# A change to a kernel

A Trainium2 kernel in raw Bass. Each change is traced through the code before it is run; then its result is given, and at the end why.

## The inputs

From the reference program:

~~~python
D_MODEL = 1024
BATCH = 1
SEQ = 2048
DEPTH = 1
PLE_DIM = 256
HG_HEADS = 8
HG_KEY = 128
HG_VAL = 128
HG_KWIDTH = HG_HEADS * HG_KEY
HG_WIDTH = HG_HEADS * HG_VAL
HG_CHUNK = 64
S5_GROUP = 16
S5_WIDTH = 512
S5_GROUPS = S5_WIDTH // S5_GROUP
S5_STATE = 64
DT_MIN = 0.001
DT_MAX = 0.1
NORM_EPS = 1e-6
IN_SIZES = (HG_KWIDTH, HG_KWIDTH, HG_WIDTH, HG_WIDTH, S5_WIDTH, S5_WIDTH, D_MODEL, D_MODEL)
IN_COLS = HG_KWIDTH * 2 + HG_WIDTH * 2 + S5_WIDTH * 2 + D_MODEL * 2
kernel_name = "hybrid_hgrn2_s5_gated_block"
_drawn_inputs = setup_inputs
def setup_inputs(seed: int = 0) -> dict:
    key = jax.random.key(seed)
    ks = jax.random.split(key, 24)
    n = lambda k, shape, scale: jax.random.normal(k, shape, jnp.float32) * scale
    L, G, N, C = DEPTH, S5_GROUPS, S5_STATE, S5_GROUP
    a_im_base = jnp.pi * jnp.arange(N, dtype=jnp.float32)
    return {
        "x": n(ks[0], (BATCH, SEQ, D_MODEL), 1.0),
        "p": n(ks[1], (DEPTH, BATCH, SEQ, PLE_DIM), 1.0),
        "norm_g": 1.0 + n(ks[2], (L, D_MODEL), 0.02),
        "w_in": n(ks[3], (L, D_MODEL, IN_COLS), D_MODEL ** -0.5),
        "hg_lb": n(ks[4], (DEPTH + 1, HG_KWIDTH), 0.1),
        "hg_norm_g": 1.0 + n(ks[5], (L, HG_WIDTH), 0.02),
        "w_o_hg": n(ks[6], (L, HG_WIDTH, D_MODEL), HG_WIDTH ** -0.5),
        "s5_a_re": -0.5 + n(ks[7], (L, G, N), 0.01),
        "s5_a_im": a_im_base[None, None, :] + n(ks[8], (L, G, N), 0.01),
        "s5_log_dt": jax.random.uniform(ks[9], (L, G), jnp.float32, math.log(DT_MIN), math.log(DT_MAX)),
        "s5_b_re": n(ks[10], (L, G, N, C), (2.0 * C) ** -0.5),
        "s5_b_im": n(ks[11], (L, G, N, C), (2.0 * C) ** -0.5),
        "s5_c_re": n(ks[12], (L, G, C, N), N ** -0.5),
        "s5_c_im": n(ks[13], (L, G, C, N), N ** -0.5),
        "s5_d": n(ks[14], (L, G, C), 1.0),
        "w_glu": n(ks[15], (L, S5_WIDTH, 2 * S5_WIDTH), S5_WIDTH ** -0.5),
        "b_glu": n(ks[16], (L, 2 * S5_WIDTH), 0.01),
        "w_o_s5": n(ks[17], (L, S5_WIDTH, D_MODEL), S5_WIDTH ** -0.5),
        "w_out": n(ks[18], (L, D_MODEL, D_MODEL), D_MODEL ** -0.5),
        "ple_norm_g": 1.0 + n(ks[19], (L, D_MODEL), 0.02),
        "w_ple": n(ks[20], (L, PLE_DIM, D_MODEL), PLE_DIM ** -0.5),
        "w_ple_gate": n(ks[21], (L, D_MODEL, D_MODEL), D_MODEL ** -0.5),
        "final_norm_g": 1.0 + n(ks[22], (D_MODEL,), 0.02),
    }
def setup_inputs(seed=0):
    import zlib
    import numpy as np
    out = dict(_drawn_inputs(seed))
    spreads = {}
    factors = {'norm_g': 4.389,
     'hg_norm_g': 60.724,
     's5_a_re': 64.0,
     's5_a_im': 52.616,
     's5_log_dt': 53.472,
     's5_b_re': 64.0,
     's5_b_im': 64.0,
     's5_c_re': 64.0,
     's5_c_im': 64.0,
     'b_glu': 168.24,
     'ple_norm_g': 200.0,
     'final_norm_g': 22.472,
     'p': 3.542,
     'w_ple': 3.544,
     'w_ple_gate': 5.042}
    for name, (base, spread) in spreads.items():
        noise = np.random.default_rng([zlib.crc32(name.encode()), seed]).standard_normal(out[name].shape)
        drawn = base * np.exp(spread * noise) if base else spread * noise
        out[name] = __import__('jax').numpy.asarray(drawn.astype(out[name].dtype))
    for name, factor in factors.items():
        out[name] = (out[name] * factor).astype(out[name].dtype)
    return out
~~~

## The kernel

This version passes the check below. Parts that the changes do not touch are left out, as marked.

~~~python
from contextlib import ExitStack
import concourse.bass as bass
from concourse import mybir
F32 = mybir.dt.float32
F32R = mybir.dt.float32r
U32 = mybir.dt.uint32
ALU = mybir.AluOpType
ACT = mybir.ActivationFunctionType
ds = bass.ds
P = 128
SEQ = 2048
D = 1024
KT = D // P
TT = 512
NT = SEQ // TT
HEADS = 8
CH = 64
NCH = TT // CH
NPAIR = TT // P
EPS = 1e-6
S5W = 512
S5KT = S5W // P
# ... lines 23 to 25 left out
GC = 16
NS = 64
SC = 8
NCK = SEQ // SC
# ... lines 30 to 32 left out
QB, FB, IB, GB = 0, 8, 16, 24
UB, ZB, HB, SB = 32, 36, 40, 48
class Bufs:
    keep = None
    def __init__(self, nc, tag):
        self.nc, self.tag, self.stack, self.nums = nc, tag, ExitStack(), []
    def __enter__(self):
        self.stack.__enter__()
        return self
    def __exit__(self, *a):
        return self.stack.__exit__(*a)
    def sb(self, name, shape, dt=F32):
        return self.stack.enter_context(self.nc.sbuf_tensor(f"{self.tag}_{name}", shape, dt))
    def ps(self, name, shape=(P, TT)):
        return self.stack.enter_context(self.nc.psum_tensor(f"{self.tag}_{name}", list(shape), F32))
    def sem(self, name):
        s = self.stack.enter_context(self.nc.semaphore(f"{self.tag}_{name}"))
        self.nums.append(s.num)
        return s
    def pool_dma_sem(self, name):
        return self.keep.enter_context(self.nc.semaphore(f"{self.tag}_{name}"))
    def clear(self):
        nums = sorted(self.nums)
        starts = [n for n in nums if n - 1 not in nums]
        ends = [n for n in nums if n + 1 not in nums]
        for lo, hi in zip(starts, ends):
            self.nc.gpsimd.sem_clear(range(lo, hi + 1))
        self.nc.all_engine_barrier()
    def block(self):
        self.stack.callback(self.clear)
        return self.stack.enter_context(self.nc.Block())
def split_matmuls(pe, out, w_hi, w_lo, u_hi, u_lo, first, last):
    pe.matmul(out, w_hi, u_hi, start=first, stop=False)
    pe.matmul(out, w_hi, u_lo, start=False, stop=False)
    return pe.matmul(out, w_lo, u_hi, start=False, stop=last)
def prefetch(sp, c, blocks):
    for half, src in enumerate(blocks):
        dst = c["raw"][:, half]
        if len(src.shape) == 4:
            dst, src = dst.rearrange("p (b k) c -> p b k c", b=src.shape[0]), src.rearrange("b p k c -> p b k c")
        sp.dma_start(dst, src).then_inc(c["prefetched"][half], 16)
def prefetched(sp, c, number, raw_in):
# ... lines 75 to 206 stand in the diff
        qe = m.sb("qe", [P, NPAIR, 3, CH])
        ke = m.sb("ke", [P, NPAIR, 3, CH])
# ... lines 209 to 221 left out
        pf, pg, pi, pq = (m.ps(n) for n in ("pf", "pg", "pi", "pq"))
        pk, pv, psc, po = (m.ps(n) for n in ("pk", "pv", "psc", "po"))
        raw_in = [m.sem(f"raw_in{i}") for i in range(2)]
        w_hi_done, w_lo_done, proj_done = m.sem("w_hi"), m.sem("w_lo"), m.sem("proj")
        turned, kv_done, o_done, ms_done = (m.sem(n) for n in ("turned", "kv", "o", "ms"))
        sigf, sigg, iv_done, lf_done = (m.sem(n) for n in ("sigf", "sigg", "ivc", "lfd"))
        coef_done, e2_done, e1_done = m.sem("coefd"), m.sem("e2"), m.sem("e1")
        ivn_done, osq_done, ln_done, rstd_done = (m.sem(n) for n in ("ivn", "osqd", "ln", "rstdd"))
        ken_done, masked, states, sg_done = (m.sem(n) for n in ("kend", "masked", "states", "sgd"))
        lfin_done, scan_done, arg_done, d_done = (m.sem(n) for n in ("lfin", "scan", "arg", "d"))
        ke_done, qe_done, yn_done, y_done = (m.sem(n) for n in ("ked", "qed", "yn", "yd"))
        k_near_done, k_far_done, q_near_done, q_far_done = (m.sem(n) for n in ("knear", "kfar", "qnear", "qfar"))
# ... lines 234 to 240 stand in the diff
                head(h, False, False)
# ... lines 242 to 259 stand in the diff
                for t in range(NT - 1 if last else NT):
# ... lines 261 to 274 stand in the diff
                    ins = split_matmuls(pe, out[:], w_hi[:, kind, k], w_lo[:, kind, k], u_hi[:, k, at], u_lo[:, k, at],
                                        k == 0, k == KT - 1)
                ins.then_inc(proj_done, 1)
            def turn(s, first):
# ... lines 279 to 281 left out
                for p in range(NPAIR):
                    at = slice(p * P, (p + 1) * P)
                    pe.transpose(pk[:, at], ke[:, p, 1:3].rearrange("p a j -> p (a j)"), c["ident"][:]).then_inc(turned, 1)
                pe.wait_ge(iv_done, s + 1)
                for p in range(NPAIR):
                    at = slice(p * P, (p + 1) * P)
                    pe.transpose(pv[:, at], iv[:, at], c["ident"][:]).then_inc(turned, 1)
# ... lines 289 to 338 left out
            attend(STEPS - 1, False)
            mean_square(STEPS - 1)
# ... lines 341 to 347 stand in the diff
                act.activation(ivn[:].rearrange("p a n -> p (a n)"), pv[:], ACT.Copy).then_inc(ivn_done, 1)
            def scale_states(s, new_head):
                for p in range(1 if new_head else 0, NPAIR):
                    act.wait_ge(g_done, s * NPAIR + p)
                    act.activation(S[:, p], G[:, (p + 1) % 2], ACT.Copy, scale=coef[:, 2 * p:2 * p + 1]).then_inc(states, 1)
            def norm(s, first):
# ... lines 354 to 356 left out
                act.activation(osq[:], po[:], ACT.Square).then_inc(osq_done, 1)
                act.wait_ge(osq_done, s + 1)
                act.activation(osq_hi[:], osq[:], ACT.Copy).then_inc(osq_hi_done, 1)
                act.wait_ge(ms_done, s + 1)
                act.activation(osq[:], psc[:], ACT.Ln, scale=1.0 / P, bias=c["eps"][:]).then_inc(ln_done, 1)
                act.wait_ge(ln_done, s + 1)
                act.activation(osq[:], osq[:], ACT.Exp, scale=-0.5).then_inc(rstd_done, 1)
            def head(h, first, last):
                for t in range(NT):
# ... lines 366 to 384 left out
                    act.activation(lf[:], lf[:], ACT.Ln).then_inc(lf_done, 1)
# ... lines 386 to 388 left out
                    act.activation(coef[:], coef[:], ACT.Exp).then_inc(coef_done, 1)
                    act.wait_ge(d_done, n + 1)
                    act.activation(b[:], lf[:], ACT.Exp, scale=-1.0).then_inc(e2_done, 1)
                    act.activation(lf[:], lf[:], ACT.Exp).then_inc(e1_done, 1)
                    act.wait_ge(proj_done, n * 4 + 3)
                    act.activation(iv[:], pi[:], ACT.Copy).then_inc(iv_done, 1)
                    if split:
                        round_weights(h + 1, 2)
                    if recur:
                        norm(n - 1, first and t == 1)
# ... lines 399 to 406 stand in the diff
            norm(STEPS - 1, False)
        @block.vector
        def _(dve):
            mids = b[:].rearrange("p (n j) -> p n j", j=CH)[:, :, CH // 2 - 1:CH // 2]
            ends = b[:].rearrange("p (n j) -> p n j", j=CH)[:, :, CH - 1:CH]
            chunks = lambda x: x[:].rearrange("p (n j) -> p n j", j=CH)
            half = lambda x, i: x[:].rearrange("p (a b j) -> p a b j", b=2, j=CH)[:, :, i]
# ... lines 414 to 420 stand in the diff
                dve.wait_ge(turned, (s + 1) * 3 * NPAIR)
                dve.tensor_copy(ken[:].rearrange("p a n -> p (a n)"), pk[:]).then_inc(ken_done, 1)
                dve.copy_predicated(sT[:], c["causal"][:].rearrange("p (a n) -> p a n", a=1).to_broadcast([P, NPAIR, P]).bitcast(U32),
# ... lines 424 to 446 left out
                dve.scalar_tensor_tensor(y[:], po[:], c["hg_g"][:, ds(h, 1)], osq[:], ALU.mult, ALU.mult).then_inc(yn_done, 1)
                dve.wait_ge(yn_done, s + 1)
                dve.tensor_tensor(y[:], y[:], sg[:, t % 2], ALU.mult).then_inc(y_done, 1)
            def head(h, first, last):
                for t in range(NT):
# ... lines 452 to 457 left out
                    dve.tensor_scalar(lf[:], sig[:], c["omlb"][:, ds(h, 1)], c["lb"][:, ds(h, 1)], ALU.mult,
                                      ALU.add).then_inc(lfin_done, 1)
# ... lines 460 to 467 left out
                    dve.tensor_tensor_scan(b[:], c["restart"][:], lf[:], 0.0, ALU.mult, ALU.add).then_inc(scan_done, 1)
# ... lines 469 to 494 left out
                    dve.scalar_tensor_tensor(qe[:, :, 2], half(pq, 1), c["nomlb"][:, ds(h, 1)], half(lf, 1), ALU.mult, ALU.mult
                                             ).then_inc(q_near_done, 1)
                    dve.scalar_tensor_tensor(qe[:, :, 0], half(pq, 0), c["nomlb"][:, ds(h, 1)], half(lf, 0), ALU.mult, ALU.mult
                                             ).then_inc(qe_done, 1)
                    dve.wait_ge(q_near_done, n + 1)
                    dve.tensor_tensor(qe[:, :, 1], qe[:, :, 2], second, ALU.mult).then_inc(q_far_done, 1)
                    if recur:
# ... lines 502 to 510 stand in the diff
            turned_scores(STEPS - 1)
            carry_state(STEPS - 1, False, False)
# ... lines 513 to 521 stand in the diff
        w_lo = m.sb("w_lo", [P, 2, KT, P], F32R)
        stage = m.sb("stage", [P, NT, TT])
# ... lines 524 to 538 left out
        Z = m.sb("Z", [P, 2, SC + 1, GC])
# ... lines 540 to 549 left out
        ps = [m.ps(f"ps{t}") for t in range(NT)]
        py = [m.ps(f"py{q}") for q in range(2)]
        px, pin = m.ps("px"), m.ps("pin")
        raw_in = [m.sem(f"raw_in{i}") for i in range(2)]
        par_in, u_in = m.sem("par_in"), [m.sem(f"u_in{i}") for i in range(2)]
        w_hi_done, w_lo_done, proj_done = m.sem("w_hi_d"), m.sem("w_lo_d"), m.sem("proj")
        sig_done, staged, stored = m.sem("sig"), m.sem("staged"), m.pool_dma_sem("stored")
# ... lines 557 to 564 left out
        block = m.block()
        def slots(engine, body):
# ... lines 567 to 570 left out
            with engine.Fori(1, PAIRS // 2 - 1) as i:
                for r in range(2):
                    body(i * 2 + (Z_BLOCKS + r), i * 2 + r, r, False, False)
            for p in (PAIRS - 2, PAIRS - 1):
                body(Z_BLOCKS + p, p, p % 2, False, p == PAIRS - 1)
# ... lines 576 to 582 stand in the diff
                    sp.dma_start(U[:, r, q], src).then_inc(u_in[r], 16)
            def body(b, p, r, first, last):
                if not (last or (p is not None and isinstance(p, int) and p == PAIRS - 2)):
                    sp.wait_ge(w_lo_done, b + 1)
# ... lines 587 to 593 stand in the diff
                    if not first:
                        sp.wait_ge(y_done, p)
                    load_u(p + 1, 1 - r)
                sp.wait_ge(msb_done, p * 2 + 2)
                for j in range(SC):
# ... lines 599 to 605 stand in the diff
                             (dt[NS:P], a["s5_log_dt"][1:2].to_broadcast([NS, PAIRS]))):
                sp.dma_start(dst, src).then_inc(par_in, 16)
            slots(sp, body)
            sp.wait_ge(w_lo_done, NB)
            prefetch(sp, c, [a["w_glu"][0:2], a["w_glu"][2:4]])
            sp.wait_ge(gelu_done, PAIRS)
            for q in range(2):
                sp.dma_start(a["ys"][GRP - 2 + q].rearrange("c j n -> j c n"), ysb[:, 1, q]).then_inc(last_y_out, 16)
            sp.wait_ge(last_y_out, 32)
        @block.gpsimd
        def _(pool):
            pool.iota(nn[:], pattern=[[1, NCK]], base=0, channel_multiplier=0,
                      allow_small_or_imprecise_dtypes=True).then_inc(consts_done, 1)
            pool.iota(kk[:, 0:SC + 1], pattern=[[1, SC + 1]], base=0, channel_multiplier=0,
                      allow_small_or_imprecise_dtypes=True).then_inc(consts_done, 1)
            pool.iota(kk[:, SC + 1:NL], pattern=[[-1, SC]], base=SC - 1, channel_multiplier=0,
                      allow_small_or_imprecise_dtypes=True).then_inc(consts_done, 1)
            pool.memset(w_intra[:], 0.0).then_inc(zeroed, 1)
            pool.memset(Hp[:], 0.0).then_inc(zeroed, 1)
            pool.wait_ge(zeroed, 2)
            def store_y(p, r):
                pool.wait_ge(gelu_done, p + 1)
                for q in range(2):
                    dst = a["ys"][ds(p * 2 + q, 1)].rearrange("a c j n -> (a j) c n")
                    pool.dma_start(dst, ysb[:, r, q]).then_inc(ys_out[r], 16)
            def body(b, p, r, first, last):
                if p is not None and not first:
# ... lines 633 to 646 stand in the diff
                pool.wait_ge(ys_out[r], 16 * PAIRS - 32 * r)
        @block.tensor
        def _(pe):
            def project(b, r, t, first, ks=range(KT)):
                if not first and ks[0] == 0:
                    pe.wait_ge(staged, (b - 1) * NT + t + 1)
                at = slice(t * TT, (t + 1) * TT)
                for k in ks:
                    ins = split_matmuls(pe, ps[t][:], w_hi[:, r, k], w_lo[:, r, k], u_hi[:, k, at], u_lo[:, k, at],
                                        k == 0, k == KT - 1)
                if ks[-1] == KT - 1:
                    ins.then_inc(proj_done, 1)
            def body(b, p, r, first, last):
                pe.wait_ge(w_lo_done, b + 1)
# ... lines 661 to 702 left out
        def _(act):
# ... lines 704 to 707 left out
            def round_weights(b, r):
                act.wait_ge(raw_in[r], (b // 2) * 16 + 16 if isinstance(b, int) else b * 8 - r * 8 + 16)
                act.activation(w_hi[:, r], raw[:, r], ACT.Copy).then_inc(w_hi_done, 1)
            def gelu(p, r):
# ... lines 712 to 714 left out
                for q in range(2):
                    ins = act.activation(ysb[:, r, q], py[q][:, 0:NCK], ACT.Gelu_apprx_tanh)
                ins.then_inc(gelu_done, 1)
            def body(b, p, r, first, last):
                if p is not None:
# ... lines 720 to 722 left out
                    act.activation(trig[:], trig[:], ACT.Sin, scale=TWO_PI).then_inc(trig_done, 1)
                    act.wait_ge(mats_done, p + 1)
                    act.activation(w_in_t[:].rearrange("p k n -> p (k n)"), px[:, 0:2 * P], ACT.Copy).then_inc(turned_done, 1)
                for t in range(NT):
# ... lines 727 to 736 stand in the diff
                    if t == 0:
                        if not last:
                            round_weights(b + 1, 1 - r)
            round_weights(0, 0)
# ... lines 741 to 750 left out
        def _(dve):
# ... lines 752 to 846 left out
                        dve.scalar_tensor_tensor(msb[:, q, 0], c["ident"][0:GC, 0:GC], dd[:, q, pc], src[:, 0:GC],
                                                 ALU.mult, ALU.add).then_inc(msb_done, 1)
# ... lines 849 to 870 left out
            def body(b, p, r, first, last):
                if p is not None:
# ... lines 873 to 882 stand in the diff
                elif not last:
                    split_weights(b + 1, 1 - r)
                if p is not None:
# ... lines 886 to 894 left out
def phase_tail(nc, c, a):
    BANKS, XS = 6, 4
# ... lines 897 to 905 left out
    with Bufs(nc, "t") as m:
        two = lambda n, kt: [m.sb(f"{n}_{x}", [P, kt, TT], F32R) for x in ("hi", "lo")]
# ... lines 908 to 912 left out
        raw = c["raw"][:].rearrange("p a k c -> p a (k c)")
        w_hi = m.sb("w_hi", [P, 2, KT * P], F32R)
        w_lo = m.sb("w_lo", [P, 2, KT * P], F32R)
# ... lines 916 to 920 left out
        sq, sumsq = m.sb("sq", [P, TT]), m.sb("sumsq", [P, TT])
        rstd = m.sb("rstd", [P, 2, TT])
        ps = [m.ps(f"ps{i}") for i in range(BANKS)]
        ms = [m.ps(f"ms{i}") for i in range(2)]
        filled = [m.sem(f"filled{i}") for i in range(BANKS)]
        drained = [m.sem(f"drained{i}") for i in range(BANKS)]
        raw_in = [m.sem(f"raw_in{i}") for i in range(2)]
# ... lines 928 to 930 left out
        h_in, stored = m.pool_dma_sem("h_in"), m.pool_dma_sem("stored")
        last_stored = m.sem("last_stored")
        w_hi_done, w_lo_done = m.sem("w_hi_d"), m.sem("w_lo_d")
# ... lines 934 to 937 left out
        sq_done, summed = m.sem("sq_d"), m.sem("summed")
        ms_done, ln_done, rstd_done = m.sem("ms_d"), m.sem("ln_d"), m.sem("rstd_d")
        n_set, n_hi_done, n_lo_done, fin_done = m.sem("n_set"), m.sem("n_hi"), m.sem("n_lo"), m.sem("fin")
        block = m.block()
# ... lines 942 to 990 left out
        def _(sp):
            weights = dict(glu="w_glu", os5="w_o_s5", ple="w_ple", ohg="w_o_hg", out="w_out", pgate="w_ple_gate")
            def load_weights(sec, i, half):
                n = KT // KTS[sec]
                sp.dma_start(raw[:, half].rearrange("p (b k c) -> p b k c", b=n, c=P),
                             a[weights[sec]][i * n:(i + 1) * n].rearrange("b p k c -> p b k c")).then_inc(raw_in[half], 16)
# ... lines 997 to 1022 left out
            def unit(sec, t, body, u, i, first, last):
# ... lines 1024 to 1027 left out
                if nxt:
                    sp.wait_ge(w_lo_done, u + 1)
# ... lines 1030 to 1036 stand in the diff
                sp.wait_ge(fin_done, (NT - 1) * KT + k + 1)
                sp.dma_start(a["out"][k, :, (NT - 1) * TT:], h[:, k]).then_inc(last_stored, 16)
            sp.wait_ge(last_stored, 16 * KT)
        XPRO = [("y", k) for k in range(S5KT)] + [("o", k) for k in range(KT)]
        XBODY = [("p", k) for k in range(PLEKT)] + XPRO
# ... lines 1042 to 1044 left out
        def _(pool):
# ... lines 1046 to 1149 left out
            def round_weights(half, loads):
                act.wait_ge(raw_in[half], loads)
                act.activation(w_hi[:, half], raw[:, half], ACT.Copy).then_inc(w_hi_done, 1)
            def one_over_rms(which, t, preload=True):
                if preload:
                    act.preload_act_table_set("natural_log_exp_and_others")
                if which and not (isinstance(t, int) and t == 0):
                    act.wait_ge(fin_done, t * KT)
                act.wait_ge(ms_done, t * 2 + which + 1)
                act.activation(rstd[:, which], ms[which][:], ACT.Ln, scale=1.0 / D, bias=c["eps"][:]).then_inc(ln_done, 1)
                act.wait_ge(ln_done, t * 2 + which + 1)
                act.activation(rstd[:, which], rstd[:, which], ACT.Exp, scale=-0.5).then_inc(rstd_done, 1)
            def square(number, k):
                if not (isinstance(number, int) and number == 0):
                    act.wait_ge(summed, number)
                act.activation(sq[:], h[:, k], ACT.Square).then_inc(sq_done, 1)
# ... lines 1166 to 1258 left out
                dve.scalar_tensor_tensor(xn[:, k % 2], h[:, k], c["ple_g"][:, k:k + 1], rstd[:, 0], ALU.mult, ALU.mult
                                         ).then_inc(n_set, 1)
# ... lines 1261 to 1284 left out
                        dve.scalar_tensor_tensor(r[:, half], p_, c["b_glu"][:, i:i + 1], sgb[:, i % 2], ALU.add, ALU.mult
                                                 ).then_inc(drained[x.bank], 1)
# ... lines 1287 to 1339 left out
                dve.scalar_tensor_tensor(h[:, k], h[:, k], c["fin_g"][:, k:k + 1], rstd[:, 1], ALU.mult, ALU.mult
                                         ).then_inc(fin_done, 1)
# ... lines 1342 to 1348 left out
def build(nc, a):
    with ExitStack() as keep, Bufs(nc, "c") as m:
        Bufs.keep = keep
        c = dict(norm_g=m.sb("norm_g", [P, KT]), ple_g=m.sb("ple_g", [P, KT]), fin_g=m.sb("fin_g", [P, KT]),
                 hg_g=m.sb("hg_g", [P, HEADS]), b_glu=m.sb("b_glu", [P, KT]), lb=m.sb("lb", [P, HEADS]),
                 omlb=m.sb("omlb", [P, HEADS]), nomlb=m.sb("nomlb", [P, HEADS]), eps=m.sb("eps", [P, 1]),
                 ones=m.sb("ones", [P, P], F32R), ident=m.sb("ident", [P, P]), causal=m.sb("causal", [P, P]),
# ... lines 1356 to 1367 stand in the diff
               gates=(2 * KT, P, SEQ))
def columns(v):
# ... lines 1370 to 1384 left out
    half = glu.shape[0] // 2
    laid_out = dict(
        x=time_last(x[0]), p=time_last(p[0, 0]), norm_g=columns(norm_g[0]), w_in=weight_blocks(w_in[0]),
        hg_lb=hg_lb.reshape(2, HEADS, P).transpose(2, 0, 1), hg_norm_g=columns(hg_norm_g[0]), w_o_hg=weight_blocks(w_o_hg[0]),
# ... lines 1389 to 1406 left out
~~~

## The check

Each version is built for the chip and then run in the instruction-level simulator with its race detector on. The run must end, and the outputs must be finite and agree with the reference within bounds. A version can fail by a data race, a semaphore race, a deadlock, NaN or inf, wrong values, a read of memory that it has not written, or a refusal by the build. The simulator fills memory that was never written with NaN and refuses most reads of bytes that still belong to an earlier tile. The race detector takes semaphore waits and drains, with what follows from them, as order. Queue order serves between TensorE's matmuls and transposes, except in the row-tile case below; on another engine it does not order a compute instruction's write after an earlier compute instruction's read, whatever the distance. It also counts as data races, when nothing orders them, two engines on one PSUM bank and 32-partition quadrant, reads included; two matmuls from different row tiles of one tiling mode into one bank and quadrant; and two Pool instructions in which different Q7 cores both read or both write the same 16 partitions, the cores being counted from each operand's start partition. A wait on an engine's compute instruction covers its earlier compute instructions. Most reads of SBUF or PSUM bytes last written under another tensor's name are refused, padding included.

## Change 1, to the kernel above

~~~diff
--- before.py
+++ after.py
@@ -75,132 +75,22 @@
     for half in range(2):
         sp.wait_ge(c["prefetched"][half], 16 * number + 16)
         sp.sem_inc(raw_in[half], 16)
-def phase_norm_in(nc, c, a, u_hi, u_lo):
+def phase_head(nc, c, a, xs, u_hi, u_lo):
     FIRST = 4
-    with Bufs(nc, "n0") as m:
-        xs = c["xs"]
-        sq = m.sb("sq", [P, 2, TT])
-        rstd = m.sb("rstd", [P, 2, TT])
-        u = m.sb("u", [P, 4, TT])
-        lb2 = m.sb("lb2", [P, 2, HEADS])
-        lbm = m.sb("lbm", [P, HEADS])
-        lbs = m.sb("lbs", [P, HEADS])
-        ms = m.ps("ms", (P, NT, TT))
-        first_in, x_in = [m.sem(f"first_in{i}") for i in range(FIRST)], [m.sem(f"x_in{i}") for i in range(1, NT)]
-        small_in = m.sem("small_in")
-        sq_done, ms_done, ln_done, rstd_done = (m.sem(n) for n in ("sq", "ms", "ln", "rstd"))
-        u_done, hi_done, lo_done = (m.sem(n) for n in ("u", "hi", "lo"))
-        ones_done, lb_done, lbe_done = m.sem("ones"), m.sem("lb"), m.sem("lbe")
-        mk = m.sem("masks")
-        block = m.block()
-        @block.sync
-        def _(sp):
-            for i in range(FIRST):
-                ks = slice(i * KT // FIRST, (i + 1) * KT // FIRST)
-                sp.dma_start(xs[:, ks, 0:TT], a["x"][:, ks, 0:TT]).then_inc(first_in[i], 16)
-            for dst, src in ((c["norm_g"][:], a["norm_g"]), (c["ple_g"][:], a["ple_norm_g"]),
-                             (c["fin_g"][:], a["final_norm_g"]), (c["hg_g"][:], a["hg_norm_g"]),
-                             (c["b_glu"][:], a["b_glu"]), (lb2[:], a["hg_lb"])):
-                sp.dma_start(dst, src).then_inc(small_in, 16)
-            for t in range(1, NT):
-                sp.dma_start(xs[:, :, t * TT:(t + 1) * TT], a["x"][:, :, t * TT:(t + 1) * TT]).then_inc(x_in[t - 1], 16)
-            prefetch(sp, c, [a["w_in"][FB], a["w_in"][GB]])
-        @block.gpsimd
-        def _(pool):
-            pool.memset(c["ones"][:].bitcast(F32), 1.0).then_inc(ones_done, 1)
-            pool.memset(c["ident"][:], 0.0).then_inc(mk, 1)
-            pool.memset(c["causal"][:], 1.0).then_inc(mk, 1)
-            pool.memset(c["restart"][:], 1.0).then_inc(mk, 1)
-            pool.wait_ge(mk, 3)
-            pool.affine_select(out=c["ident"][:], in_=c["ident"][:], compare_op=ALU.not_equal, fill=1.0,
-                               base=0, pattern=[[-1, P]], channel_multiplier=1).then_inc(mk, 1)
-            pool.affine_select(out=c["causal"][:], in_=c["causal"][:], compare_op=ALU.is_ge, fill=0.0,
-                               base=0, pattern=[[1, P]], channel_multiplier=-1).then_inc(mk, 1)
-            pool.memset(c["restart"][:].rearrange("p (n j) -> p n j", j=CH)[:, :, 0:1], 0.0).then_inc(mk, 1)
-        @block.tensor
-        def _(pe):
-            pe.wait_ge(ones_done, 1)
-            for n in range(NT * KT):
-                t, k = n // KT, n % KT
-                pe.wait_ge(sq_done, n + 1)
-                pe.matmul(ms[:, t], c["ones"][:].bitcast(F32), sq[:, n % 2], start=k == 0, stop=k == KT - 1).then_inc(ms_done, 1)
-        @block.scalar
-        def _(act):
-            def square(n):
-                t, k = n // KT, n % KT
-                if t == 0 and k % (KT // FIRST) == 0:
-                    act.wait_ge(first_in[k // (KT // FIRST)], 16)
-                elif k == 0:
-                    act.wait_ge(x_in[t - 1], 16)
-                if n >= 2:
-                    act.wait_ge(ms_done, n - 1)
-                act.activation(sq[:, n % 2], xs[:, k, t * TT:(t + 1) * TT], ACT.Square).then_inc(sq_done, 1)
-            def one_over_rms(t):
-                act.wait_ge(ms_done, KT * (t + 1))
-                if t >= 2:
-                    act.wait_ge(u_done, KT * (t - 1))
-                act.activation(rstd[:, t % 2], ms[:, t], ACT.Ln, scale=1.0 / D, bias=c["eps"][:]).then_inc(ln_done, 1)
-                act.wait_ge(ln_done, t + 1)
-                act.activation(rstd[:, t % 2], rstd[:, t % 2], ACT.Exp, scale=-0.5).then_inc(rstd_done, 1)
-            for k in range(KT):
-                square(k)
-            act.preload_act_table_set("natural_log_exp_and_others")
-            act.wait_ge(lb_done, 1)
-            one_over_rms(0)
-            act.wait_ge(lb_done, 3)
-            act.activation(lb2[:], lb2[:], ACT.Exp).then_inc(lbe_done, 1)
-            for t in range(NT):
-                for k in range(KT):
-                    n = t * KT + k
-                    act.wait_ge(u_done, n + 1)
-                    act.activation(u_hi[:, k, t * TT:(t + 1) * TT], u[:, n % 4], ACT.Copy).then_inc(hi_done, 1)
-                    if t + 1 < NT and k < KT // 2:
-                        square(t * KT + KT + 2 * k)
-                        square(t * KT + KT + 2 * k + 1)
-                    if t + 1 < NT and k == KT - 2:
-                        one_over_rms(t + 1)
-        @block.vector
-        def _(dve):
-            def split_lo(n):
-                t, k = n // KT, n % KT
-                dve.wait_ge(hi_done, n + 1)
-                at = slice(t * TT, (t + 1) * TT)
-                dve.tensor_tensor(u_lo[:, k, at], u[:, n % 4], u_hi[:, k, at].bitcast(F32), ALU.subtract).then_inc(lo_done, 1)
-            dve.memset(c["eps"][:], EPS).then_inc(lb_done, 1)
-            dve.wait_ge(small_in, 16 * 6)
-            dve.tensor_tensor(lbm[:], lb2[:, 0], lb2[:, 1], ALU.max).then_inc(lb_done, 1)
-            dve.wait_ge(lb_done, 2)
-            dve.tensor_tensor(lb2[:], lb2[:], lbm[:].rearrange("p (a h) -> p a h", a=1).to_broadcast([P, 2, HEADS]),
-                              ALU.subtract).then_inc(lb_done, 1)
-            for t in range(NT):
-                dve.wait_ge(rstd_done, t + 1)
-                for k in range(KT):
-                    n = t * KT + k
-                    if n >= 4:
-                        dve.wait_ge(lo_done, n - 3)
-                    dve.scalar_tensor_tensor(u[:, n % 4], xs[:, k, t * TT:(t + 1) * TT], c["norm_g"][:, k:k + 1], rstd[:, t % 2],
-                                             ALU.mult, ALU.mult).then_inc(u_done, 1)
-                    if n >= 2:
-                        split_lo(n - 2)
-                if t == 0:
-                    dve.wait_ge(lbe_done, 1)
-                    dve.tensor_tensor(lbs[:], lb2[:, 0], lb2[:, 1], ALU.add).then_inc(lb_done, 1)
-                    dve.wait_ge(lb_done, 4)
-                    dve.reciprocal(lbs[:], lbs[:]).then_inc(lb_done, 1)
-                    dve.wait_ge(lb_done, 5)
-                    dve.tensor_tensor(c["lb"][:], lb2[:, 0], lbs[:], ALU.mult).then_inc(lb_done, 1)
-                    dve.wait_ge(lb_done, 6)
-                    dve.tensor_scalar(c["omlb"][:], c["lb"][:], -1.0, 1.0, ALU.mult, ALU.add).then_inc(lb_done, 1)
-                    dve.tensor_scalar(c["nomlb"][:], c["lb"][:], 1.0, None, ALU.subtract).then_inc(lb_done, 1)
-            split_lo(NT * KT - 2)
-            split_lo(NT * KT - 1)
-def phase_hgrn(nc, c, a, u_hi, u_lo):
     STEPS = HEADS * NT
     KIND = [FB, GB, IB, QB]
+    NW = NCK // NT
     with Bufs(nc, "hg") as m:
         raw = c["raw"]
         w_hi = m.sb("w_hi", [P, 4, KT, P], F32R)
         w_lo = m.sb("w_lo", [P, 4, KT, P], F32R)
+        with Bufs(nc, "n0") as first_bufs:
+            raw_b = first_bufs.sb("raw_b", [P, 2, KT, P])
+            stage = first_bufs.sb("stage", [P, S5KT, TT])
+            sq = first_bufs.sb("sq", [P, 4, TT])
+            sumsq = first_bufs.sb("sumsq", [P, 2, TT])
+            rstd = first_bufs.sb("rstd", [P, 2, TT])
+            lb2, lbm, lbs = (first_bufs.sb(n, [P, k, HEADS]) for n, k in (("lb2", 2), ("lbm", 1), ("lbs", 1)))
         sig = m.sb("sig", [P, TT])
         lf = m.sb("lf", [P, TT])
         b = m.sb("b", [P, TT])
@@ -234,7 +124,17 @@
         r_done, g_done, psc_zeroed, span_done = (m.sem(n) for n in ("r", "g", "psc_zeroed", "span_d"))
         osq_hi_done, osq_lo_done = m.sem("osq_hi_d"), m.sem("osq_lo_d")
         zeroed, o_out, last_out = m.sem("zeroed"), m.pool_dma_sem("o_out"), m.sem("last_out")
+        first_in, x_in = [m.sem(f"first_in{i}") for i in range(FIRST)], [m.sem(f"x_in{i}") for i in range(1, NT)]
+        raw_b_in = [m.sem(f"raw_b_in{i}") for i in range(2)]
+        small_in, late_in = m.sem("small_in"), m.sem("late_in")
+        u_stored = [m.sem(f"u_stored{i}") for i in range(S5KT)]
+        w_hi_b_done, w_lo_b_done = m.sem("w_hi_b"), m.sem("w_lo_b")
+        sq_done, added, xms_done, xln_done, xrstd_done = (m.sem(n) for n in ("sq", "added", "xms", "xln", "xrstd"))
+        u_done, hi_done, lo_done = (m.sem(n) for n in ("u", "hi", "lo"))
+        u_filled, u_staged = m.sem("u_filled"), m.sem("u_staged")
+        ones_done, lb_done, lbe_done, mk = m.sem("ones"), m.sem("lb"), m.sem("lbe"), m.sem("masks")
         block = m.block()
+        tile_of = lambda t: slice(t * TT, (t + 1) * TT)
         def heads(engine, head):
             head(0, True, False)
             with engine.Fori(1, HEADS - 1) as h:
@@ -242,18 +142,45 @@
             head(HEADS - 1, False, True)
         @block.sync
         def _(sp):
+            def load_weights(h, kind):
+                sp.wait_ge(w_lo_done, h * 4 + kind + 1)
+                sp.dma_start(raw[:, kind % 2], a["w_in"][ds(h + KIND[kind], 1)].rearrange("a p k c -> (a p) k c")
+                             ).then_inc(raw_in[kind % 2], 16)
             def head(h, first, last):
-                for kind in range(2 if first else 0, 4):
-                    sp.wait_ge(w_lo_done, h * 4 + kind - 1)
-                    sp.dma_start(raw[:, kind % 2], a["w_in"][ds(h + KIND[kind], 1)].rearrange("a p k c -> (a p) k c")
-                                 ).then_inc(raw_in[kind % 2], 16)
-            prefetched(sp, c, 0, raw_in)
+                if not first:
+                    for kind in range(4):
+                        load_weights(h, kind)
+            def store_u(t, b):
+                sp.wait_ge(u_staged, t * S5KT + b + 1)
+                dst = a["us"].rearrange("(k g) c j n -> k (g c) j n", k=S5KT)[b, :, :, t * NW:(t + 1) * NW]
+                sp.dma_start(dst, stage[:, b].rearrange("p (j n) -> p j n", j=SC)).then_inc(u_stored[b], 16)
+            for i in range(FIRST):
+                ks = slice(i * KT // FIRST, (i + 1) * KT // FIRST)
+                sp.dma_start(xs[:, ks, 0:TT], a["x"][:, ks, 0:TT]).then_inc(first_in[i], 16)
+            for i in range(2):
+                sp.dma_start(raw[:, i], a["w_in"][UB + i]).then_inc(raw_in[i], 16)
+            for dst, src in ((c["norm_g"][:], a["norm_g"]), (lb2[:], a["hg_lb"]), (c["hg_g"][:], a["hg_norm_g"])):
+                sp.dma_start(dst, src).then_inc(small_in, 16)
+            for i in range(2):
+                sp.dma_start(raw_b[:, i], a["w_in"][UB + 2 + i]).then_inc(raw_b_in[i], 16)
+            for t in range(1, NT):
+                sp.dma_start(xs[:, :, tile_of(t)], a["x"][:, :, tile_of(t)]).then_inc(x_in[t - 1], 16)
+            for dst, src in ((c["ple_g"][:], a["ple_norm_g"]), (c["fin_g"][:], a["final_norm_g"]), (c["b_glu"][:], a["b_glu"])):
+                sp.dma_start(dst, src).then_inc(late_in, 16)
+            for t in range(NT):
+                for b in range(S5KT):
+                    if t == 1 and b < 2:
+                        load_weights(0, b)
+                    if t == NT - 1 and b >= 2:
+                        load_weights(0, b)
+                    store_u(t, b)
             heads(sp, head)
-            sp.wait_ge(w_lo_done, HEADS * 4)
-            prefetch(sp, c, [a["w_in"][UB], a["w_in"][UB + 1]])
+            sp.wait_ge(w_lo_done, HEADS * 4 + 2)
+            prefetch(sp, c, [a["w_in"][ZB], a["w_in"][ZB + 1]])
             sp.wait_ge(y_done, STEPS)
             sp.dma_start(a["o_gated"][HEADS - 1, :, (NT - 1) * TT:], y[:]).then_inc(last_out, 16)
             sp.wait_ge(last_out, 16)
+            sp.wait_ge(late_in, 16 * 3)
         @block.gpsimd
         def _(pool):
             def head(h, first, last):
@@ -261,14 +188,64 @@
                     pool.wait_ge(y_done, h * NT + t + 1)
                     pool.dma_start(a["o_gated"][ds(h, 1), :, t * TT:(t + 1) * TT].rearrange("a p n -> (a p) n"),
                                    y[:]).then_inc(o_out, 16)
+            pool.memset(c["ones"][:].bitcast(F32), 1.0).then_inc(ones_done, 1)
+            pool.memset(c["ident"][:], 0.0).then_inc(mk, 1)
+            pool.memset(c["causal"][:], 1.0).then_inc(mk, 1)
+            pool.memset(c["restart"][:], 1.0).then_inc(mk, 1)
+            pool.wait_ge(mk, 3)
+            pool.affine_select(out=c["ident"][:], in_=c["ident"][:], compare_op=ALU.not_equal, fill=1.0,
+                               base=0, pattern=[[-1, P]], channel_multiplier=1).then_inc(mk, 1)
+            pool.affine_select(out=c["causal"][:], in_=c["causal"][:], compare_op=ALU.is_ge, fill=0.0,
+                               base=0, pattern=[[1, P]], channel_multiplier=-1).then_inc(mk, 1)
+            pool.memset(c["restart"][:].rearrange("p (n j) -> p n j", j=CH)[:, :, 0:1], 0.0).then_inc(mk, 1)
+            for i in range(2):
+                pool.wait_ge(w_hi_b_done, i + 1)
+                pool.tensor_tensor(w_lo[:, 2 + i], raw_b[:, i], w_hi[:, 2 + i].bitcast(F32), ALU.subtract).then_inc(w_lo_b_done, 1)
+            for t in range(1, NT):
+                for k in range(1, KT):
+                    pool.wait_ge(sq_done, t * KT + k + 1)
+                    if k == 1 and t >= 3:
+                        pool.wait_ge(xms_done, KT + t - 2)
+                    elif k > 1:
+                        pool.wait_ge(added, (t - 1) * (KT - 1) + k - 1)
+                    before = sq[:, 0] if k == 1 else sumsq[:, t % 2]
+                    pool.tensor_tensor(sumsq[:, t % 2], before, sq[:, k % 4], ALU.add).then_inc(added, 1)
+            pool.wait_ge(sigf, 1)
             pool.memset(sT[:], 0.0).then_inc(zeroed, 1)
             heads(pool, head)
             pool.wait_ge(o_out, 16 * STEPS - 16)
         @block.tensor
         def _(pe):
+            def normed_blocks(t):
+                for half in range(2):
+                    pair = (2 * half, 2 * half + 1)
+                    if t == 0:
+                        pe.wait_ge((w_lo_done, w_lo_b_done)[half], 2)
+                    else:
+                        pe.wait_ge(u_staged, (t - 1) * S5KT + pair[1] + 1)
+                    for k in range(KT):
+                        if half == 0:
+                            pe.wait_ge(lo_done, t * KT + k + 1)
+                        elif k == 3 and t + 1 < NT:
+                            pe.wait_ge(added, (t + 1) * (KT - 1))
+                            pe.matmul((pk, pv)[(t + 1) % 2][:], c["ones"][:].bitcast(F32), sumsq[:, (t + 1) % 2],
+                                      start=True, stop=True).then_inc(xms_done, 1)
+                        for b in pair:
+                            ins = split_matmuls(pe, (pf, pg, pi, pq)[b][:], w_hi[:, b, k], w_lo[:, b, k],
+                                                u_hi[:, k, tile_of(t)], u_lo[:, k, tile_of(t)], k == 0, k == KT - 1)
+                            if k == KT - 1:
+                                ins.then_inc(u_filled, 1)
+            pe.wait_ge(ones_done, 1)
+            for k in range(KT):
+                pe.wait_ge(sq_done, k + 1)
+                pe.matmul(pk[:], c["ones"][:].bitcast(F32), sq[:, k % 4], start=k == 0, stop=k == KT - 1).then_inc(xms_done, 1)
+            for t in range(NT):
+                normed_blocks(t)
             def project(n, t, kind, new_weights):
                 if new_weights:
-                    pe.wait_ge(w_lo_done, n + kind + 1)
+                    pe.wait_ge(w_lo_done, n + kind + 3)
+                if isinstance(n, int) and n == 0:
+                    pe.wait_ge(u_staged, (NT - 1) * S5KT + kind + 1)
                 out = (pf, pg, pi, pq)[kind]
                 at = slice(t * TT, (t + 1) * TT)
                 for k in range(KT):
@@ -341,7 +318,7 @@
         @block.scalar
         def _(act):
             def round_weights(h, kind):
-                act.wait_ge(raw_in[kind % 2], (h * 2 + kind // 2 + 1) * 16)
+                act.wait_ge(raw_in[kind % 2], (h * 2 + kind // 2 + 2) * 16)
                 act.activation(w_hi[:, kind], raw[:, kind % 2], ACT.Copy).then_inc(w_hi_done, 1)
             def turned_iv(s):
                 act.wait_ge(turned, s * 3 * NPAIR + 2 * NPAIR)
@@ -399,8 +376,75 @@
                     if split:
                         act.wait_ge(proj_done, n * 4 + 4)
                         round_weights(h + 1, 3)
-            for kind in range(4):
+            def square(t, k):
+                if t == 0:
+                    act.wait_ge(first_in[k // (KT // FIRST)], 16)
+                    if k >= 4:
+                        act.wait_ge(xms_done, k - 3)
+                else:
+                    act.wait_ge(x_in[t - 1], 16)
+                    if k >= 4:
+                        act.wait_ge(added, (t - 1) * (KT - 1) + max(k - 4, 1))
+                    elif t >= 2:
+                        act.wait_ge(added, (t - 2) * (KT - 1) + k + 4)
+                act.activation(sq[:, k % 4], xs[:, k, tile_of(t)], ACT.Square).then_inc(sq_done, 1)
+            def one_over_rms(t):
+                act.wait_ge(xms_done, KT + t)
+                if t >= 2:
+                    act.wait_ge(u_done, KT * (t - 1))
+                act.activation(rstd[:, t % 2], (pk, pv)[t % 2][:], ACT.Ln, scale=1.0 / D, bias=c["eps"][:]).then_inc(xln_done, 1)
+                act.wait_ge(xln_done, t + 1)
+                act.activation(rstd[:, t % 2], rstd[:, t % 2], ACT.Exp, scale=-0.5).then_inc(xrstd_done, 1)
+            def round_u(t, k):
+                act.wait_ge(u_done, t * KT + k + 1)
+                act.activation(u_hi[:, k, tile_of(t)], xs[:, k, tile_of(t)], ACT.Copy).then_inc(hi_done, 1)
+            def drain(t, b):
+                act.wait_ge(u_filled, t * S5KT + b + 1)
+                if t >= 1:
+                    act.wait_ge(u_stored[b], t * 16)
+                act.activation(stage[:, b].rearrange("p (j n) -> p j n", j=SC),
+                               (pf, pg, pi, pq)[b][:].rearrange("p (n j) -> p j n", j=SC), ACT.Copy).then_inc(u_staged, 1)
+            act.preload_act_table_set("natural_log_exp_and_others")
+            for k in range(KT):
+                square(0, k)
+            act.wait_ge(lb_done, 1)
+            one_over_rms(0)
+            for k in range(KT):
+                if k < 2:
+                    act.wait_ge(raw_in[k], 16)
+                    act.activation(w_hi[:, k], raw[:, k], ACT.Copy).then_inc(w_hi_done, 1)
+                round_u(0, k)
+                if 2 <= k < 4:
+                    act.wait_ge(raw_b_in[k - 2], 16)
+                    act.activation(w_hi[:, k], raw_b[:, k - 2], ACT.Copy).then_inc(w_hi_b_done, 1)
+                elif k >= 4:
+                    square(1, k - 4)
+            for k in range(4, KT):
+                square(1, k)
+            drain(0, 0)
+            drain(0, 1)
+            act.wait_ge(lb_done, 3)
+            act.activation(lb2[:], lb2[:], ACT.Exp).then_inc(lbe_done, 1)
+            one_over_rms(1)
+            for t in range(1, NT):
+                for k in range(KT):
+                    round_u(t, k)
+                    if t + 1 < NT:
+                        square(t + 1, k)
+                    if k == 2:
+                        drain(t - 1, 2)
+                        drain(t - 1, 3)
+                for kind in range(2):
+                    drain(t, kind)
+                    if t == NT - 1:
+                        round_weights(0, kind)
+                if t + 1 < NT:
+                    one_over_rms(t + 1)
+            for kind in range(2, 4):
+                drain(NT - 1, kind)
                 round_weights(0, kind)
+            for sem in u_stored:
+                act.wait_ge(sem, NT * 16)
             heads(act, head)
             turned_iv(STEPS - 1)
             scale_states(STEPS - 1, False)
@@ -414,7 +458,7 @@
             second = coef[:].rearrange("p (a b) -> p a b", b=2)[:, :, 1:2].to_broadcast([P, NPAIR, CH])
             col = lambda x: x.rearrange("p (n a) -> p n a", a=1)
             def split_weights(h, kind):
-                dve.wait_ge(w_hi_done, h * 4 + kind + 1)
+                dve.wait_ge(w_hi_done, h * 4 + kind + 3)
                 dve.tensor_tensor(w_lo[:, kind], raw[:, kind % 2], w_hi[:, kind].bitcast(F32),
                                   ALU.subtract).then_inc(w_lo_done, 1)
             def turned_scores(s):
@@ -502,9 +546,44 @@
                         gate(n - 1, h - 1 if t == 0 else h, (t - 1) % NT)
                     if split:
                         split_weights(h + 1, 3)
+            def normalise(t, k):
+                dve.scalar_tensor_tensor(xs[:, k, tile_of(t)], xs[:, k, tile_of(t)], c["norm_g"][:, k:k + 1], rstd[:, t % 2],
+                                         ALU.mult, ALU.mult).then_inc(u_done, 1)
+            def split_u(t, k):
+                dve.wait_ge(hi_done, t * KT + k + 1)
+                dve.tensor_tensor(u_lo[:, k, tile_of(t)], xs[:, k, tile_of(t)], u_hi[:, k, tile_of(t)].bitcast(F32),
+                                  ALU.subtract).then_inc(lo_done, 1)
+            def lower_bounds():
+                dve.tensor_tensor(lbm[:, 0], lb2[:, 0], lb2[:, 1], ALU.max).then_inc(lb_done, 1)
+                dve.wait_ge(lb_done, 2)
+                dve.tensor_tensor(lb2[:], lb2[:], lbm[:].to_broadcast([P, 2, HEADS]), ALU.subtract).then_inc(lb_done, 1)
+                dve.wait_ge(lbe_done, 1)
+                dve.tensor_tensor(lbs[:, 0], lb2[:, 0], lb2[:, 1], ALU.add).then_inc(lb_done, 1)
+                dve.wait_ge(lb_done, 4)
+                dve.reciprocal(lbs[:, 0], lbs[:, 0]).then_inc(lb_done, 1)
+                dve.wait_ge(lb_done, 5)
+                dve.tensor_tensor(c["lb"][:], lb2[:, 0], lbs[:, 0], ALU.mult).then_inc(lb_done, 1)
+                dve.wait_ge(lb_done, 6)
+                dve.tensor_scalar(c["omlb"][:], c["lb"][:], -1.0, 1.0, ALU.mult, ALU.add).then_inc(lb_done, 1)
+                dve.tensor_scalar(c["nomlb"][:], c["lb"][:], 1.0, None, ALU.subtract).then_inc(lb_done, 1)
+            dve.memset(c["eps"][:], EPS).then_inc(lb_done, 1)
             dve.memset(psc[:], 0.0).then_inc(psc_zeroed, 1)
+            dve.wait_ge(small_in, 16 * 3)
+            for t in range(NT):
+                dve.wait_ge(xrstd_done, t + 1)
+                for k in range(KT):
+                    normalise(t, k)
+                    if t == 0 and k < 2:
+                        dve.wait_ge(w_hi_done, k + 1)
+                        dve.tensor_tensor(w_lo[:, k], raw[:, k], w_hi[:, k].bitcast(F32), ALU.subtract).then_inc(w_lo_done, 1)
+                    if k >= 1:
+                        split_u(t, k - 1)
+                split_u(t, KT - 1)
+                if t == 0:
+                    lower_bounds()
             for kind in range(4):
                 split_weights(0, kind)
+            dve.wait_ge(sigf, 1)
             dve.memset(R[:], 0.0).then_inc(r_done, 1)
             dve.wait_ge(zeroed, 1)
             heads(dve, head)
@@ -513,9 +592,8 @@
             split_square(STEPS - 1)
             gate(STEPS - 1, HEADS - 1, NT - 1)
 def phase_s5(nc, c, a, u_hi, u_lo):
-    NB, U_BLOCKS, Z_BLOCKS = 24, S5KT, 2 * S5KT
+    NB, Z_BLOCKS = 20, S5KT
     NL = 2 * SC + 1
-    NW = NCK // NT
     with Bufs(nc, "s5") as m:
         raw = c["raw"]
         w_hi = m.sb("w_hi", [P, 2, KT, P], F32R)
@@ -576,7 +654,7 @@
         @block.sync
         def _(sp):
             def load_weights(b, r):
-                sp.dma_start(raw[:, r], a["w_in"][ds(b + UB, 1)].rearrange("a p k c -> (a p) k c")).then_inc(raw_in[r], 16)
+                sp.dma_start(raw[:, r], a["w_in"][ds(b + ZB, 1)].rearrange("a p k c -> (a p) k c")).then_inc(raw_in[r], 16)
             def load_u(p, r):
                 for q in range(2):
                     src = a["us"][ds(p * 2 + q, 1)].rearrange("a c j n -> (a j) c n")
@@ -587,7 +665,6 @@
                     load_weights(b + 2, r)
                 if p is None:
                     if b == Z_BLOCKS - 1:
-                        sp.wait_ge(stored, 16 * NT * U_BLOCKS)
                         load_u(0, 0)
                     return
                 if not last:
@@ -599,7 +676,7 @@
                     rows = slice(j * GC, (j + 1) * GC)
                     sp.dma_start(w_intra[rows, r, :, j * GC:P], msb[:, :, 0:SC - j].rearrange("c q j d -> c q (j d)")
                                  ).then_inc(intra_in, 16)
-            prefetched(sp, c, 1, raw_in)
+            prefetched(sp, c, 0, raw_in)
             for dst, src in ((are[:], a["s5_a_re"]), (aim[:], a["s5_a_im"]), (bre[:], a["s5_b_re"]), (bim[:], a["s5_b_im"]),
                              (cre[:], a["s5_c_re"]), (cim[:], a["s5_c_im"]), (dd[:], a["s5_d"]),
                              (dt[0:NS], a["s5_log_dt"][0:1].to_broadcast([NS, PAIRS])),
@@ -633,14 +710,9 @@
                     store_y(p - 1, 1 - r)
                 for t in range(NT):
                     pool.wait_ge(staged, b * NT + t + 1)
-                    if p is None and b < U_BLOCKS:
-                        dst = a["us"].rearrange("(k g) c j n -> k (g c) j n", k=S5KT)[b, :, :, t * NW:(t + 1) * NW]
-                        src = stage[:, t].rearrange("p (j n) -> p j n", j=SC)
-                    else:
-                        out = a["silu_z"][b - U_BLOCKS:b - U_BLOCKS + 1] if p is None else a["gates"][ds(p, 1)]
-                        dst = out[:, :, t * TT:(t + 1) * TT].rearrange("a p n -> (a p) n")
-                        src = stage[:, t]
-                    pool.dma_start(dst, src).then_inc(stored, 16)
+                    out = a["silu_z"][b:b + 1] if p is None else a["gates"][ds(p, 1)]
+                    dst = out[:, :, t * TT:(t + 1) * TT].rearrange("a p n -> (a p) n")
+                    pool.dma_start(dst, stage[:, t]).then_inc(stored, 16)
                     pool.wait_ge(stored, (b * NT + t) * 16 + 16)
             slots(pool, body)
             for r in range(2):
@@ -727,10 +799,7 @@
                     act.wait_ge(proj_done, b * NT + t + 1)
                     if not (p is None and b == 0):
                         act.wait_ge(stored, ((b - 1) * NT + t) * 16 + 16)
-                    if p is None and b < U_BLOCKS:
-                        act.activation(stage[:, t].rearrange("p (j n) -> p j n", j=SC),
-                                       ps[t][:].rearrange("p (n j) -> p j n", j=SC), ACT.Copy).then_inc(staged, 1)
-                    elif p is None:
+                    if p is None:
                         act.activation(stage[:, t], ps[t][:], ACT.Sigmoid).then_inc(sig_done, 1)
                     else:
                         act.activation(stage[:, t], ps[t][:], ACT.Sigmoid).then_inc(staged, 1)
@@ -873,10 +942,10 @@
                     matrices, angles, taps, states = pair(p, r, first)
                     matrices()
                     angles()
-                if p is None and b >= U_BLOCKS:
+                if p is None:
                     for t in range(NT):
                         e = b * NT + t
-                        dve.wait_ge(sig_done, e - U_BLOCKS * NT + 1)
+                        dve.wait_ge(sig_done, e + 1)
                         dve.tensor_tensor(stage[:, t], ps[t][:], stage[:, t], ALU.mult).then_inc(staged, 1)
                         if t == 0:
                             split_weights(b + 1, 1 - r)
@@ -1030,7 +1099,7 @@
                     load_weights(nxt[0], nxt[1], parity(sec, body, t, i))
             for k in range(S5KT):
                 sp.dma_start(xa[:, k], y_source(k, 0)).then_inc(first_xa_in[k], 16)
-            prefetched(sp, c, 2, raw_in)
+            prefetched(sp, c, 1, raw_in)
             load_ein("glu", 0, 0)
             run(sp, unit)
             for k in range(KT):
@@ -1356,12 +1425,11 @@
                  restart=m.sb("restart", [P, TT]), raw=m.sb("raw", [P, 2, KT, P]),
                  prefetched=[m.sem(f"prefetched{i}") for i in range(2)])
         with Bufs(nc, "x") as mx:
-            c["xs"] = mx.sb("xs", [P, KT, SEQ])
+            xs = mx.sb("xs", [P, KT, SEQ])
         with Bufs(nc, "u") as mu:
             u_lo = mu.sb("lo", [P, KT, SEQ], F32R)
             u_hi = mu.sb("hi", [P, KT, SEQ], F32R)
-            phase_norm_in(nc, c, a, u_hi, u_lo)
-            phase_hgrn(nc, c, a, u_hi, u_lo)
+            phase_head(nc, c, a, xs, u_hi, u_lo)
             phase_s5(nc, c, a, u_hi, u_lo)
         phase_tail(nc, c, a)
 SCRATCH = dict(o_gated=(HEADS, P, SEQ), us=(GRP, GC, SC, NCK), ys=(GRP, GC, SC, NCK), silu_z=(S5KT, P, SEQ),
~~~

### Trace

1. The hunks in order:
- `phase_norm_in` goes. `phase_head` gets `raw_b`, `stage`, `sq` (4 slots), `sumsq`, `rstd`, `lb2`, `lbm`, `lbs` in a closed `n0` scope, under the bytes of `sig`, `lf`, `b` and later tiles.
- New semaphores, and `tile_of`.
- SP: `load_weights` waits shifted by 2; x, UB weights and parameters loaded; `us` stored; ZB prefetched.
- Pool: masks, two `w_lo` blocks, the `sumsq` chain, and a `sigf` wait before `sT`.
- PE: `normed_blocks` in `pf..pq`, and sums in `pk`/`pv`.
- ACT and DVE: squares, rms, rounding and drains; in-place normalise, `split_u`, lower bounds.
- S5: `NB` 20, U blocks gone, offsets from ZB. Tail: prefetch number 1. `build`: `xs` passed as an argument.

2. Space. `c` holds eight [P,8] tiles (256 bytes), eps (32 padded), ones, ident and causal (1536), restart (2048) and raw (8192), which makes 12064. The u pair is 131072 and w_hi plus w_lo 32768. `n0` has 8192+8192+8192+4096+4096+128 = 32896. The total with `n0` is 208800, against about 208 KiB usable by the Trainium skill's SBUF page. It fits, but the later hg tiles take 35936 in place of 32896, so the peak is 211840 and the margin about 1,000 bytes. Later hg tiles restart from the bottom of `n0`, as before.

3. Does the alias of `xs` and `u_lo` hold? Both are [P, KT, SEQ] at 4 bytes, each the first allocation after `c`. `normalise(t,k)` writes xs in place after `xrstd_done` t+1, behind all squares of tile t on ACT. `round_u` waits `u_done`. `split_u` waits `hi_done` t*8+k+1, then reads xs and writes the same elements as u_lo. No later instruction reads that part as xs. The x DMAs for other tiles touch other bytes.

4. Slots of `sq`. Square (0,4) waits `xms_done` 1, the matmul on slot 0. Squares (1,0..3) have no slot wait, but `one_over_rms(0)` earlier on ACT waits `xms_done` 8. Square (1,4) waits `added` 1 and (1,5) also 1: the first add reads slots 0 and 1. (1,6) waits 2 and (1,7) waits 3. Square (2,0) waits 4, the add that read (1,4); (2,3) waits 7. Square (3,7) waits 14+3. Every overwrite follows its reader.

5. Slots of `sumsq`. Add k=2 waits `added` (t-1)*7+1, closing the in-place chain. Slot 1 is rewritten at t=3 behind `xms_done` 9, the PE read for t=1. Slot 0 is first used at t=2. `rstd` at t=2 waits `u_done` 8 and at t=3 waits 16. Pool operands all start at partition 0, so its cores keep to their own partitions.

6. PSUM banks. Sums go to pk at t=0 and 2 and to pv at 1 and 3. The pk write for tile 2 sits in `normed_blocks(1)`, after `lo_done` values that depend on `one_over_rms(1)`, later on ACT than the pk read. The pv write for tile 3 is likewise after `lo_done` 17, behind `xrstd_done` 3. pf and pg at t=1 wait `u_staged` 2, and pi and pq wait 4. At t=3 these are 10 and 12. `project` with n=0 waits 13+kind, the matching final drain. The DVE memset of psc touches a bank the new prologue does not use; the later PE wait stands in lines left out, unchanged.

7. Deadlock through the prologue. ACT fills w_hi 0 and 1 and rounds u; DVE splits; Pool does w_lo 2 and 3 after `w_hi_b_done`, with no other wait pending. PE half 1, k=3, t=0 waits `added` 7, which needs squares (1,0..7); ACT issues them before `drain(0,0)`. `drain(0,0)` needs only half 0. Then `lb_done` 3 meets DVE's subtract and `lbe_done` releases DVE. `one_over_rms(1)` needs `xms_done` 9, already free to come. At t=1, half 1 waits `u_staged` 4, met by the drains at k==2; `added` 14 needs square (2,7), issued before `drain(1,0)`. At t=3 no sum is awaited.

8. Weight turnover. SP waits `w_lo_done` 1 and 2 at t=1, which DVE gave at t=0. ACT: `drain(3,0)` waits `u_filled` 13, so PE has finished block 0; `round_weights(0,0)` waits `raw_in[0]` 32 (UB load, then FB load) and makes `w_hi_done` 3. DVE waits 3 and makes `w_lo_done` 3; SP, between `store_u(3,1)` and `store_u(3,2)`, waits 3 and loads kind 2. ACT's `drain(3,2)` waits `u_stored[2]` 48, from stores already issued, then `raw_in[0]` 48. No cycle. Head 1, kind 0 waits `w_lo_done` 5, the split of kind 2 out of raw[0]. The last count is 34, SP's final wait. PE's `n + kind + 3` with n=4h agrees.

9. Stores. `u_stored[b]` has one DMA in flight: `drain(t,b)` waits t*16 before staging the next. The store is [128,8,64] on both sides. ACT waits all four at 64 before `heads`, so the us data has landed before the phase barrier. That replaces the removed `stored` wait in S5.

10. Bytes reused from `n0`. Who orders the first hg writes? Before `sig`, ACT has waited u_stored (stage), u_filled (raw_b via `w_lo_b_done`), xms (sumsq) and u_done of t=3 (rstd and the lower bounds, earlier on DVE). Pool's sT and DVE's R wait `sigf` 1, the first sigmoid. That sigmoid's printed needs are the projections; its exact line is left out. Projections need splits that precede DVE's `sigf` wait, so no loop shows.

11. Masks now share the phase. No consumer waits `mk` 6 by name. PE waits `w_lo_b_done` 2, later on Pool than ident, and DVE waits `zeroed` 1, later than causal and restart. A wait on an engine's compute instruction covers its earlier compute instructions, so both are ordered. eps is behind `lb_done` 1; omlb and nomlb precede tile 1's u_done and the hi_done DVE then waits. SP waits `late_in` 48 before the end.

12. Operands and names. `lbm[:]` is [P,1,8] broadcast to [P,2,8]. Pool adds only SBUF tiles, legal for it. Inner `b` names are parameters or locals; `head` on ACT and DVE still sees the tile. NW uses global NCK: 64.

13. S5. 4 Z blocks plus 16 pairs make 20. b=4 gives column block 40 = HB, and parity stays even. `sig_done` e+1 starts at 1. At b=0, t=0 ACT's sigmoid precedes `round_weights(1,1)`, and DVE multiplies then splits, the same order on both. PE's `staged` wait covers ACT's and DVE's reads of ps[t]. `load_u(0,0)` now falls at b=3. Prefetch numbers are 0 and 1, in two phases. The prologue of `slots` is left out; its bounds use Z_BLOCKS by the printed calls.

14. No fault was found. The riskiest new access is the write of hg tiles over `n0`, above all `sT` by an engine other than ACT; `pool.wait_ge(sigf, 1)`, its DVE twin and ACT's `u_stored` loop close it. Some risk stays in left-out lines and in the narrow space margin. The forecast is a pass.

Verdict before the run: it passes the check (chance of passing: 84 in 100).

### Result

The version passed the check. It also gave the right result on a Trainium2 chip.

## Why change 1 passed

A near version failed with a semaphore race:

~~~text
SemaphoreRace: DVE (I-3315) waits for semaphore $156 hg_small_in >= 48, which can be met by SP (I-58) (incremented it to 16), SP (I-59) (incremented it to 32), SP (I-60) (incremented it to 48) and also by SP (I-66) (incremented it to 64), SP (I-67) (incremented it to 80), SP (I-68) (incremented it to 96): on hardware the wait may pass after either.
~~~

From that version to this one:

~~~diff
--- before.py
+++ after.py
@@ -126,5 +126,6 @@
         zeroed, o_out, last_out = m.sem("zeroed"), m.pool_dma_sem("o_out"), m.sem("last_out")
         first_in, x_in = [m.sem(f"first_in{i}") for i in range(FIRST)], [m.sem(f"x_in{i}") for i in range(1, NT)]
-        raw_b_in, small_in = [m.sem(f"raw_b_in{i}") for i in range(2)], m.sem("small_in")
+        raw_b_in = [m.sem(f"raw_b_in{i}") for i in range(2)]
+        small_in, late_in = m.sem("small_in"), m.sem("late_in")
         u_stored = [m.sem(f"u_stored{i}") for i in range(S5KT)]
         w_hi_b_done, w_lo_b_done = m.sem("w_hi_b"), m.sem("w_lo_b")
@@ -147,6 +148,7 @@
                              ).then_inc(raw_in[kind % 2], 16)
             def head(h, first, last):
-                for kind in range(2 if first else 0, 4):
-                    load_weights(h, kind)
+                if not first:
+                    for kind in range(4):
+                        load_weights(h, kind)
             def store_u(t, b):
                 sp.wait_ge(u_staged, t * S5KT + b + 1)
@@ -165,8 +167,10 @@
                 sp.dma_start(xs[:, :, tile_of(t)], a["x"][:, :, tile_of(t)]).then_inc(x_in[t - 1], 16)
             for dst, src in ((c["ple_g"][:], a["ple_norm_g"]), (c["fin_g"][:], a["final_norm_g"]), (c["b_glu"][:], a["b_glu"])):
-                sp.dma_start(dst, src).then_inc(small_in, 16)
+                sp.dma_start(dst, src).then_inc(late_in, 16)
             for t in range(NT):
                 for b in range(S5KT):
-                    if t == NT - 1 and b < 2:
+                    if t == 1 and b < 2:
+                        load_weights(0, b)
+                    if t == NT - 1 and b >= 2:
                         load_weights(0, b)
                     store_u(t, b)
@@ -177,5 +181,5 @@
             sp.dma_start(a["o_gated"][HEADS - 1, :, (NT - 1) * TT:], y[:]).then_inc(last_out, 16)
             sp.wait_ge(last_out, 16)
-            sp.wait_ge(small_in, 16 * 6)
+            sp.wait_ge(late_in, 16 * 3)
         @block.gpsimd
         def _(pool):
~~~

The easiest place to break was the parameter loading on one SP queue. DVE's first `normalise` reads `c["norm_g"]`, and `lower_bounds` reads `lb2`, both behind `dve.wait_ge(small_in, 16 * 3)`. Of the parameter loads, which SP issues with no wait between them, only `norm_g`, `lb2` and `hg_g` may therefore count on `small_in`; 3 × 16 = 48.

In the near version `ple_g`, `fin_g` and `b_glu` also incremented it. The message names SP I-58 to I-60, reaching 48, and I-66 to I-68, reaching 96. DMA completion is not FIFO per issuing engine (the Trainium skill's DMA page), and its increments arrive per SDMA engine. A late load's increments could thus fill the count while `norm_g` or `lb2` was still landing. The rule is in the message, and the skill page gives the mechanism.

Here `.then_inc(late_in, 16)` takes the last three loads away, leaving exactly three increments for the wait of 48. `sp.wait_ge(late_in, 16 * 3)` holds the phase until the late ones have landed. The old phase put all six on one semaphore and was safe because it waited for all: `dve.wait_ge(small_in, 16 * 6)`.

The near version also issued the first weight loads at other points. Its message does not concern them; their effect alone is not run.

The trace in hindsight. The forecast was right. The deciding question, who increments `small_in` before DVE's wait of 48, was never asked: step 1 says only "New semaphores", and step 11 mentions `late_in` 48 merely as an end wait. The slot, bank and weight counts recount correctly, including `added` 17, `u_staged` 13 and `w_lo_done` 34. Steps 6, 10 and 13 rested partly on left-out lines: the later wait on psc, the first sigmoid, and the `slots` prologue. The pass settles for the checker the reuse of the `n0` bytes, the space margin and the absence of a deadlock; the correct chip run agrees.

To carry over. When a merged phase waits for only some of the DMAs that used to be waited for together, count every increment of that semaphore that is ordered neither after the wait nor after the increments the wait counts: the awaited value must equal the sum of exactly the loads it is meant to cover.
